# A change to a kernel

A Trainium2 kernel in raw Bass. Each change is traced through the code before it is run; then its result is given, and at the end why.

## The inputs

From the reference program:

~~~python
D_MODEL = 1024
BATCH = 1
SEQ = 1024
DEPTH = 1
PLE_DIM = 256
D_MIX = D_MODEL
GDN_HEADS = 4
GDN_DK = 128
GDN_DV = 128
GDN_QK_W = GDN_HEADS * GDN_DK
GDN_V_W = GDN_HEADS * GDN_DV
GDN_CONV = 4
GDN_CHUNK = 64
CONF_CH = D_MIX - GDN_V_W
CONF_WIDTH = 31
N_GROUPS = 8
EXPERTS_PER_GROUP = 8
N_EXPERTS = N_GROUPS * EXPERTS_PER_GROUP
TOP_K = 2
D_EXPERT = 256
MOE_BLOCK = 128
EPS = 1e-6
IN_COLS = 2 * GDN_QK_W + 2 * GDN_V_W + 2 * GDN_HEADS + 2 * CONF_CH
kernel_name = 'hybrid_gdn_conformer_hmoe_block'
_drawn_inputs = setup_inputs
def setup_inputs(seed: int = 0) -> dict:
    key = jax.random.key(seed)
    ks = jax.random.split(key, 24)
    f32 = jnp.float32
    def nrm(k, shape, scale):
        return jax.random.normal(k, shape, f32) * scale
    def gain(k, shape):
        return 1.0 + 0.05 * jax.random.normal(k, shape, f32)
    dt = jnp.exp(jax.random.uniform(ks[5], (DEPTH, GDN_HEADS), f32, np.log(1e-3), np.log(1e-1)))
    return {
        'x': nrm(ks[0], (BATCH, SEQ, D_MODEL), 1.0),
        'p': nrm(ks[1], (DEPTH, BATCH, SEQ, PLE_DIM), 1.0),
        'g_mix': gain(ks[2], (DEPTH, D_MODEL)),
        'w_in': nrm(ks[3], (DEPTH, D_MODEL, IN_COLS), D_MODEL ** -0.5),
        'w_conv_qkv': nrm(ks[4], (DEPTH, GDN_CONV, 2 * GDN_QK_W + GDN_V_W), GDN_CONV ** -0.5),
        'a_log': jnp.log(jax.random.uniform(ks[6], (DEPTH, GDN_HEADS), f32, 1.0, 16.0)),
        'dt_bias': dt + jnp.log(-jnp.expm1(-dt)),
        'g_gdn_out': gain(ks[7], (DEPTH, GDN_DV)),
        'b_glu': nrm(ks[8], (DEPTH, 2 * CONF_CH), 0.02),
        'w_conv_dw': nrm(ks[9], (DEPTH, CONF_WIDTH, CONF_CH), CONF_WIDTH ** -0.5),
        'b_conv_dw': nrm(ks[10], (DEPTH, CONF_CH), 0.02),
        'ln_conv_g': gain(ks[11], (DEPTH, CONF_CH)),
        'ln_conv_b': nrm(ks[12], (DEPTH, CONF_CH), 0.02),
        'w_out': nrm(ks[13], (DEPTH, D_MIX, D_MODEL), D_MIX ** -0.5),
        'g_moe': gain(ks[14], (DEPTH, D_MODEL)),
        'w_group_router': nrm(ks[15], (DEPTH, D_MODEL, N_GROUPS), D_MODEL ** -0.5),
        'w_expert_router': nrm(ks[16], (DEPTH, D_MODEL, N_EXPERTS), D_MODEL ** -0.5),
        'w_up': nrm(ks[17], (DEPTH, N_EXPERTS, D_MODEL, 2 * D_EXPERT), D_MODEL ** -0.5),
        'w_down': nrm(ks[18], (DEPTH, N_EXPERTS, D_EXPERT, D_MODEL), D_EXPERT ** -0.5),
        'g_ple': gain(ks[19], (DEPTH, D_MODEL)),
        'w_ple_gate': nrm(ks[20], (DEPTH, D_MODEL, D_MODEL), D_MODEL ** -0.5),
        'w_ple_proj': nrm(ks[21], (DEPTH, PLE_DIM, D_MODEL), PLE_DIM ** -0.5),
        'g_final': gain(ks[22], (D_MODEL,)),
    }
def setup_inputs(seed=0):
    import zlib
    import numpy as np
    out = dict(_drawn_inputs(seed))
    spreads = {}
    factors = {'b_glu': 3.714, 'ln_conv_b': 4.496, 'g_ple': 6.908}
    for name, (base, spread) in spreads.items():
        noise = np.random.default_rng([zlib.crc32(name.encode()), seed]).standard_normal(out[name].shape)
        drawn = base * np.exp(spread * noise) if base else spread * noise
        out[name] = __import__('jax').numpy.asarray(drawn.astype(out[name].dtype))
    for name, factor in factors.items():
        out[name] = (out[name] * factor).astype(out[name].dtype)
    return out
~~~

## The kernel

This version passes the check below. Parts that the changes do not touch are left out, as marked.

~~~python
from contextlib import ExitStack
import concourse.bass as bass
from concourse import mybir
P = 128
F32 = mybir.dt.float32
F32R = mybir.dt.float32r
F16 = mybir.dt.float16
BF16 = mybir.dt.bfloat16
I32 = mybir.dt.int32
ALU = mybir.AluOpType
ACT = mybir.ActivationFunctionType
AX = mybir.AxisListType
# ... lines 13 to 30 left out
def hybrid_block_kernel(nc, x, p, g_mix, w_in, w_conv_qkv, a_log, dt_bias, g_gdn_out, b_glu,
                        w_conv_dw, b_conv_dw, ln_conv_g, ln_conv_b, w_out, g_moe, w_group_router,
                        w_expert_router, w_up, w_down, g_ple, w_ple_gate, w_ple_proj, g_final, out):
    T, D = x.shape[1], x.shape[2]
    NT, NJ = T // P, D // P
    H, DK = a_log.shape[1], g_gdn_out.shape[1]
    QKV = w_conv_qkv.shape[2]
    NQ = QKV // P
    KQ = w_conv_qkv.shape[1]
    KC, CF = w_conv_dw.shape[1], w_conv_dw.shape[2]
# ... lines 41 to 45 left out
    NE = w_expert_router.shape[2]
    C = 64
    NOV = 2 * T // C
    NPR = NE // 2
    NIP = NPR + NOV + 1
    y_rows = nc.dram_tensor("y_rows", (2 * T, D), F32, kind="Internal").ap()
    top = ExitStack()
    G2 = range(2)
    def sb(name, shape, dt=F32, ctx=None):
        return (ctx or top).enter_context(nc.sbuf_tensor(name, shape, dt))
    def psum(name, shape, dt=F32, ctx=None):
        return (ctx or top).enter_context(nc.psum_tensor(name, shape, dt))
# ... lines 58 to 67 left out
    with top:
# ... lines 69 to 73 left out
        qkvT = sb("qkvT", [P, NQ, T], ctx=proj)
# ... lines 75 to 87 left out
        def at_right(name, shape, dt=F32):
            return tables.enter_context(nc.sbuf_tensor(name, shape, dt, side="right"))
# ... lines 90 to 102 left out
        def for_taps(name, shape, dt=F32):
            return taps_only.enter_context(nc.sbuf_tensor(name, shape, dt, side="right"))
# ... lines 105 to 139 left out
        a_sq, a_hi, a_wh, a_drain = (sem("act_" + n) for n in ("sq", "hi", "wh", "drain"))
        v_xn, v_lo, v_low, v_u, v_tap, v_conv = (sem("dve_" + n) for n in ("xn", "lo", "low", "u", "tap", "conv"))
# ... lines 142 to 150 left out
        with ExitStack() as c1:
            xs = qkvT[:, 0:NT, :]
# ... lines 153 to 186 left out
            def _(act):
# ... lines 188 to 190 left out
                for v in (b_glu, b_conv_dw, ln_conv_g, ln_conv_b, g_gdn_out):
                    n = v.shape[1] // P
# ... lines 193 to 200 left out
                def high(t):
                    act.wait_ge(p_T, t + 1)
                    nc.scalar.activation(n1[0][:, :, t * P:(t + 1) * P], ps_x[t % 2], ACT.Copy).then_inc(a_hi, 1)
                def vectors():
                    act.wait_ge(*p_steps.sem_at("vecs"))
                    nc.scalar.activation(vecT[:, 0, 0:KC * NC_], ps_v[:, 0, 0:KC * NC_], ACT.Copy)
                    nc.scalar.activation(vecT[:, 1, 0:RV], ps_v[:, 1, 0:RV], ACT.Copy).then_inc(*a_steps("vecs"))
                def w_high(b):
# ... lines 209 to 211 left out
                    nc.scalar.activation(wh[wslot(b)], wraw[b % 2][:], ACT.Copy).then_inc(a_wh, 1)
                def drain(b):
# ... lines 214 to 216 left out
                    for h in G2:
# ... lines 218 to 224 left out
                        elif kind[b] == "z":
                            nc.scalar.activation(zT[:, i, HF[h]], ps[:, h, :], ACT.Copy).then_inc(a_drain, 1)
                        else:
# ... lines 228 to 232 left out
                            nc.scalar.activation(cin[c][:, KQ - 1 + 512 * h:KQ - 1 + 512 * (h + 1)], ps[:, h, :],
                                                 ACT.Copy).then_inc(a_drain, 1)
                def decay_inputs():
                    act.wait_ge(*p_steps.sem_at("ba"))
                    nc.scalar.activation(ba[:], ps_ba[:, :, 2 * H:4 * H], ACT.Copy).then_inc(*a_steps("ba"))
# ... lines 238 to 270 left out
                nc.scalar.activation(wba[:, :, 0:2 * H], wbraw[:], ACT.Copy).then_inc(*a_steps("ba_hi"))
# ... lines 272 to 282 left out
            def _(pool):
# ... lines 284 to 298 left out
                for t in range(NT):
                    pool.wait_ge(a_sq, t + 1)
                    nc.gpsimd.tensor_scalar(ss[:, t:t + 1], ss[:, t:t + 1], 1.0 / D, EPS, ALU.mult, ALU.add).then_inc(*g_steps(f"ms{t}"))
# ... lines 302 to 326 left out
            def _(dve):
# ... lines 328 to 339 left out
                def low(t):
                    dve.wait_ge(a_hi, t + 1)
                    nc.vector.tensor_tensor(n1[1][:, :, t * P:(t + 1) * P], ps_x[t % 2],
                                            n1[0][:, :, t * P:(t + 1) * P].bitcast(F32), ALU.subtract).then_inc(v_lo, 1)
                def w_low(b):
                    dve.wait_ge(a_wh, b + 1)
                    nc.vector.tensor_tensor(wl[wslot(b)], wraw[b % 2][:], wh[wslot(b)].bitcast(F32),
                                            ALU.subtract).then_inc(v_low, 1)
# ... lines 348 to 368 left out
                nc.vector.tensor_tensor(wba[:, :, 2 * H:4 * H], wbraw[:], wba[:, :, 0:2 * H].bitcast(F32), ALU.subtract).then_inc(*v_steps("ba_lo"))
# ... lines 370 to 396 left out
                def conv(n):
                    dst = qkvT[:, n, :]
# ... lines 399 to 426 left out
                    dve.wait_ge(*v_steps.sem_at("sp"))
# ... lines 428 to 513 left out
            def _(pe):
# ... lines 515 to 518 left out
                def turn(t):
# ... lines 520 to 523 left out
                    for j in range(NJ):
                        last = nc.tensor.transpose(ps_x[t % 2][:, j, :], xn[t % 2][:, j:D:NJ], ident[:])
# ... lines 526 to 613 left out
        wo_raw = [qkvT[:, NT + s, :] for s in range(NWO)]
# ... lines 615 to 621 left out
        v_one = Steps(sem("dve_one"), ["ms", "rc", "bk"] + both("vb") + ["eq"] + both("c8", "cr") + ["ee"] + both("qk", "lt") + ["ec"] + elim)
# ... lines 623 to 629 left out
        with ExitStack() as c4:
            def two(name, shape=F4):
                return [sb(f"{name}_{g}", shape, ctx=c4) for g in G2]
# ... lines 633 to 674 left out
            def _(act):
                def turned(i, c):
                    n = "qkv".index(c)
                    for g in G2:
# ... lines 679 to 682 left out
                        nc.scalar.activation(qkvs[g][:, H * n:H * (n + 1), :], qkvT[:, H * n:H * (n + 1), tok(i, g)],
                                             ACT.Silu).then_inc(*a_one(f"sil{c}{g}"))
                def keys(i):
                    for g in G2:
# ... lines 687 to 689 left out
                        nc.scalar.activation(kt[i % 2][g][:], Bk[g][:], ACT.Copy).then_inc(*a_one(f"kt{g}"))
# ... lines 691 to 700 left out
                def blocks(i):
                    for g in G2:
# ... lines 703 to 705 left out
                        nc.scalar.activation(Y[g][:], A[g][0][:], ACT.Copy).then_inc(*a_one(f"y8{g}"))
                def kept(i, l):
                    for g in G2:
# ... lines 709 to 711 left out
                        if l < 6:
                            for c in CK:
                                last = nc.scalar.activation(U[g][c, :, c], A[g][1][c, :, c], ACT.Copy)
                            last.then_inc(*a_two(f"U{l}{g}"))
                        else:
                            nc.scalar.activation(U[g][CK[1], :, CK[0]], A[g][0][CK[1], :, CK[1]], ACT.Copy).then_inc(*a_two(f"U{l}{g}"))
                def corner(i):
                    for g in G2:
                        act.wait_ge(*p_two.sem_at(f"Y6{g}", i))
                        nc.scalar.activation(Y[g][CK[0], :, CK[1]], A[g][1][CK[0], :, CK[0]], ACT.Copy, scale=-1.0).then_inc(*a_two(f"Y6{g}"))
# ... lines 722 to 733 left out
                def solved(i, g):
# ... lines 735 to 739 left out
                    nc.scalar.activation(va[:], Bk[1][:], ACT.Copy).then_inc(*a_two(f"va{g}"))
# ... lines 741 to 884 left out
            def _(dve):
# ... lines 886 to 906 left out
                def corners(i):
                    for g in G2:
                        dve.wait_ge(*p_one.sem_at(f"KK{g}", i))
                        dve.wait_ge(*g_one.sem_at(f"d8{g}", i))
                        nc.vector.tensor_tensor(d8[g][:], Bk[2 + g][:], d8[g][:], ALU.mult).then_inc(*v_one(f"c8{g}"))
                    for g in G2:
                        dve.wait_ge(*v_one.sem_at(f"c8{g}", i))
# ... lines 914 to 937 left out
                def eliminate(i, columns):
                    for m in columns:
# ... lines 940 to 944 left out
                        nc.vector.tensor_tensor(X8[:, :, 0:m], X8[:, :, 0:m], tmp8[:, :, 0:m], ALU.subtract).then_inc(*v_one(f"ex{m}"))
                def level(i, l):
                    for g in G2:
                        dve.wait_ge(*p_two.sem_at(f"X{l}{g}", i))
                        for c in CK if l < 5 else CK[0:1]:
                            last = nc.vector.tensor_tensor(X[g][c, :, c], X[g][c, :, c], A[g][0][c, :, c], ALU.subtract)
                        last.then_inc(*v_two(f"X{l}{g}"))
                    for g in G2:
                        dve.wait_ge(*p_two.sem_at(f"Y{l}{g}", i))
                        for c in CK:
                            last = nc.vector.tensor_tensor(Y[g][c, :, c], Y[g][c, :, c], A[g][1][c, :, c], ALU.subtract)
# ... lines 956 to 969 left out
                def remainder(i, g):
# ... lines 971 to 975 left out
                    nc.vector.tensor_tensor(R[:], vb[i % 2][g][:], Bk[0][:], ALU.subtract).then_inc(*v_two(f"R{g}"))
# ... lines 977 to 1251 left out
        NG = w_group_router.shape[2]
        NR = NG + NE
        FE = w_down.shape[2]
        hres = qkvT[:, 0:NT, :]
        xn_rows = nc.dram_tensor("xn_rows", (T, D), F32, kind="Internal").ap()
# ... lines 1257 to 1283 left out
        with ExitStack() as c5:
            wo = [sb(f"wo_{n}", [P, NJ, D], F32R, c5) for n in ("hi", "lo")]
            mix = [[sb(f"mix_{n}{g}", [P, NJ, P], F32R, c5) for n in ("hi", "lo")] for g in G2]
            xr = [sb(f"xr{g}", [P, D], ctx=c5) for g in G2]
            xn2 = [sb(f"xn2{g}", [P, D], ctx=c5) for g in G2]
            xT = sb("xT", [P, NJ, P], ctx=c5)
            gB = sb("gB", [P, D], ctx=c5)
            wr = sb("wr", [P, NJ, NRP], ctx=c5)
            junk5 = sb("junk5", [P, D], BF16, c5)
# ... lines 1293 to 1317 left out
            def _(act):
# ... lines 1319 to 1322 left out
                def mix_high(t, g):
# ... lines 1324 to 1326 left out
                    nc.scalar.activation(mix[g][0][:, 0:H, :], zT[:, :, tok], ACT.Copy)
                    nc.scalar.activation(mix[g][0][:, H:NJ, :], convT[:, :, tok], ACT.Copy).then_inc(o_mh, 1)
                def channels(t):
# ... lines 1330 to 1332 left out
                    nc.scalar.activation(xT[:, 0:4, :], ps_T[:, 0:4, :], ACT.Copy)
                    nc.scalar.activation(xT[:, 4:8, :], ps_T[:, 4:8, :], ACT.Copy).then_inc(o_xT, 1)
                mix_high(0, 0)
                for j in range(NJ):
                    act.wait_ge(s_wo[j % NWO], 16 * (j // NWO + 2))
                    nc.scalar.activation(wo[0][:, j, :], wo_raw[j % NWO], ACT.Copy).then_inc(s_wo_hi, 1)
                def step(t, g, i, last):
# ... lines 1340 to 1345 left out
                    nc.scalar.activation(junk5[:].unsqueeze(1), tile(t), ACT.Square, scale=float(D) ** -0.5, accum_out=s1[g][:]).then_inc(o_sq, 1)
# ... lines 1347 to 1361 left out
            def _(dve):
                def mix_low(t, g):
                    dve.wait_ge(o_mh, t + 1)
                    tok = ds(t * P, P)
                    nc.vector.tensor_tensor(mix[g][1][:, 0:H, :], zT[:, :, tok], mix[g][0][:, 0:H, :].bitcast(F32), ALU.subtract)
                    nc.vector.tensor_tensor(mix[g][1][:, H:NJ, :], convT[:, :, tok], mix[g][0][:, H:NJ, :].bitcast(F32),
                                            ALU.subtract).then_inc(o_ml, 1)
# ... lines 1369 to 1372 left out
                for j in range(NJ):
                    dve.wait_ge(s_wo_hi, j + 1)
                    nc.vector.tensor_tensor(wo[1][:, j, :], wo_raw[j % NWO], wo[0][:, j, :].bitcast(F32), ALU.subtract).then_inc(s_wo_lo, 1)
# ... lines 1376 to 1446 left out
        NS = 2
# ... lines 1448 to 1451 left out
        def at_edge(name, shape, dt=F32):
            return edge.enter_context(nc.sbuf_tensor(name, shape, dt, side="right"))
        xg = [at_edge(f"xg{k}", [P, D]) for k in range(NS)]
        xg_x = at_edge("xg_x", [C, D])
# ... lines 1456 to 1472 left out
        with ExitStack() as c6:
# ... lines 1474 to 1501 left out
            def _(sp):
                for k in range(NS):
                    for c in G2:
                        fetch_up(sp, k, c, NPR * c + k)
                    for c in G2:
                        fetch_down(sp, k, c, NPR * c + k)
            @blk.vector
            def _(dve):
# ... lines 1510 to 1529 left out
                tt(t8["gd"][:], lgG, t1["gm"][:].to_broadcast(W8), ALU.subtract, "gd")
# ... lines 1531 to 1534 left out
                tt(t8["d"][:], t8["ing"][:], t1["m1"][:].to_broadcast(W8), ALU.subtract)
# ... lines 1536 to 1561 left out
                tt(ovs[:], cum[:], nex[:], ALU.subtract)
# ... lines 1563 to 1571 left out
                then(nc.vector.tensor_scalar(t2["up"][:], t2["ev"][:], NPR - 0.5, None, ALU.is_ge))
                then(nc.vector.scalar_tensor_tensor(t2["ep"][:], t2["up"][:], -float(NPR), t2["ev"][:], ALU.mult, ALU.add))
# ... lines 1574 to 1576 left out
                tt(t2["b"][:], t2["a"][:], t2["ep"][:], ALU.subtract)
                then(nc.vector.scalar_tensor_tensor(t2["c"][:], t2["b"][:], float(NPR - 1), t2["mp"][:], ALU.add, ALU.mult))
# ... lines 1579 to 1601 left out
            def _(pool):
# ... lines 1603 to 1615 left out
                for t in (xg[0], xg[1], xg_x):
# ... lines 1617 to 1621 left out
                for k in range(NS):
                    pool.wait_ge(s_idx, k + 1)
                    gather(xg[k][:], s_gat[k], gi[k][:, 0:1])
# ... lines 1625 to 1627 left out
                nc.scalar.activation(t8["ge"][:], t8["gd"][:], ACT.Exp).then_inc(s_ra, 1)
                act.wait_ge(s_rv, at["m2"])
                nc.scalar.activation(t1["ex"][:], t1["m2"][:], ACT.Exp).then_inc(s_ra, 1)
            @blk.tensor
            def _(pe):
                pe.wait_ge(s_iota, 9)
                pe.wait_ge(s_rv, at["ohs"])
                flat = ohs[:].rearrange("p t e -> p (t e)")
                for t in range(NT):
                    last = nc.tensor.matmul(ps_tot[:, 0:NE], on16[:], ohs[:, t, :], start=t == 0, stop=t == NT - 1)
                last.then_inc(s_rp, 1)
                earlier = ps_pre[:].rearrange("p t e -> p (t e)")
                nc.tensor.matmul(earlier, stri[:], flat, start=True, stop=False)
                for t in range(1, NT):
                    last = nc.tensor.matmul(earlier[:, NE * t:], on16[:], flat[:, :NE * (NT - t)], start=False, stop=t == NT - 1)
                last.then_inc(s_rp, 1)
                pe.wait_ge(s_rv, at["onehots"])
                for n in range(2 * NT):
                    last = nc.tensor.matmul(ps_tab[:, 0:NIP], sl16[:, n, :], it16[:, n, :], start=n == 0, stop=n == 2 * NT - 1)
                last.then_inc(s_rp, 1)
        wup_x = sb("wup_x", [P, NJ, 2 * FE], ctx=wring)
        wdn_x = sb("wdn_x", [P, NJF, D], ctx=wring)
        NWJ = NJ + p.shape[3] // P
# ... lines 1651 to 1664 stand in the diff
            j -= p.shape[3] // P
            return w_ple_gate[0, j * P:(j + 1) * P, :] if j >= 0 else w_ple_proj[0, p.shape[3] + j * P:p.shape[3] + (j + 1) * P, :]
        p_tok = p
        s_sto = [sem(f"s_sto{k}") for k in range(NS)]
        s_T, s_x0, s_x1, s_u, s_sil, s_h, s_hT, s_hx, s_d, s_y0, s_y1 = (
            sem("moe_" + n) for n in ("T", "x0", "x1", "u", "sil", "h", "hT", "hx", "d", "y0", "y1"))
        s_ogat, s_oup, s_odn, s_osto, s_oidx = (sem("over_" + n) for n in ("gat", "up", "dn", "sto", "idx"))
        s_oT, s_ox0, s_ox1, s_ou, s_osil, s_oh, s_ohT, s_ohx, s_od, s_oy0, s_oy1 = (
            sem("over_" + n) for n in ("T", "x0", "x1", "u", "sil", "h", "hT", "hx", "d", "y0", "y1"))
        PD = p.shape[3]
        NJP = PD // P
        s_gfin = sem("s_gfin")
        s_fy = [sem(f"s_fy{g}") for g in G2]
        s_fz = [sem(f"s_fz{g}") for g in G2]
        s_fp = [sem(f"s_fp{g}") for g in G2]
        yy = [convT[:, g, :] for g in G2]
        yz = [convT[:, 2 + g, :] for g in G2]
        pin = [sb(f"pin{g}", [P, PD], ctx=wgs) for g in G2]
        gP = zT[:, 2, :]
        gF = zT[:, 3, :]
# ... lines 1685 to 1690 stand in the diff
            xgT_x = sb("xgT_x", [P, NJ, C], ctx=c7)
            sil_x = sb("sil_x", [C, FE], ctx=c7)
            hb_x = sb("hb_x", [C, FE], ctx=c7)
            hT_x = sb("hT_x", [P, NJF, C], ctx=c7)
            ye_x = qkvT[0:C, NT + 1, :]
            si = [sb(f"si{k}", [P, 1], I32, c7) for k in range(NS)]
            xgT = [sb(f"xgT{k}", [P, NJ, P], ctx=c7) for k in range(NS)]
            sil = [sb(f"sil{k}", [P, FE], ctx=c7) for k in range(NS)]
            hb = [sb(f"hb{k}", [P, FE], ctx=c7) for k in range(NS)]
            hT = [sb(f"hT{k}", [P, NJF, P], ctx=c7) for k in range(NS)]
            ye = [qkvT[:, NT + 2 + k, :] for k in range(NS)]
            ps_x = [psum(f"ps_xg{h}", [P, NJ // 2, P], ctx=c7) for h in G2]
            ps_u = [psum(f"ps_u{k}", [P, 2 * FE], ctx=c7) for k in range(NS)]
            ps_h = psum("ps_hx", [P, NJF, 2 * P], ctx=c7)
            ps_y = psum("ps_y", [P, 2, 512], ctx=c7)
            blk = c7.enter_context(nc.Block())
            HJ = NJ // 2
# ... lines 1708 to 1714 stand in the diff
                return 32 * (i + 1)
            @blk.sync
            def _(sp):
                def fetch_over(v):
                    e = sp.value_load(eov[0:1, ds(v, 1)], min_val=0, max_val=NE - 1)
                    wait_alone(sp, s_od, v + 1)
                    sp.dma_start(wup_x[:], up_p[:, ds(e, 1), :, :]).then_inc(s_oup, 16)
                    sp.dma_start(wdn_x[:], dn_p[:, ds(e, 1), :, :]).then_inc(s_odn, 16)
                def fetch_pairs(first_, last_):
                    with sp.Fori(first_, last_) as i:
                        for k in range(NS):
                            p = NS * i + k
                            wait_alone(sp, s_u, p + 1)
                            for c in G2:
                                fetch_up(sp, k, c, ds(p + NS + NPR * c, 1))
                            wait_alone(sp, s_d, p + 1)
                            for c in G2:
                                fetch_down(sp, k, c, ds(p + NS + NPR * c, 1))
                n_over = sp.value_load(nov[0:1, 0:1], min_val=0, max_val=NOV)
                sp.sem_inc(s_od, 1)
                with sp.If(n_over > 0):
                    fetch_over(0)
                fetch_pairs(0, MID)
                with sp.If(n_over > 1):
# ... lines 1739 to 1745 stand in the diff
                        sp.wait_ge(s_T, NPR - NRAW + j + 1)
                    sp.dma_start(wg_raw[j % NRAW], wrow(j)).then_inc(s_wg[j % NRAW], 16)
                    if j == NAHEAD:
                        for g in G2:
                            sp.dma_start(pin[g][:], p_tok[0, 0, g * P:(g + 1) * P, :]).then_inc(s_fp[g], 16)
                    if j == NRAW:
# ... lines 1752 to 1762 stand in the diff
                    nc.gpsimd.tensor_copy(gi[k][:], gidx[:, p]).then_inc(s_idx, 1)
                    wait_alone(pool, s_idx, count)
                    gather(xg[k][:], s_gat[k], gi[k][:, 0:1])
                def scatter(k, p, count):
                    nc.gpsimd.tensor_copy(si[k][:], sidx[:, p]).then_inc(s_idx, 1)
                    wait_alone(pool, s_idx, count)
                    nc.gpsimd.indirect_dma_start(y_rows, bass.IndirectOffsetOnAxis(si[k][:, 0:1], 0), ye[k], None,
                                                 bounds_check=2 * T - 1, oob_is_err=False).then_inc(s_sto[k], 16)
                def turn(i, k):
                    p = NS * i + k
                    wait_alone(pool, s_T, p - NS + 1)
                    fetch_tokens(k, ds(p, 1), 2 * p - NS + 1)
                    wait_alone(pool, s_y0, p - NS + 1)
                    wait_alone(pool, s_y1, p - NS + 1)
                    scatter(k, ds(p - NS, 1), 2 * p - NS + 2)
                def over_tokens(v):
                    nc.gpsimd.tensor_copy(gi_x[:], gidx[0:C, ds(NPR + v, 1)]).then_inc(s_oidx, 1)
                    wait_alone(pool, s_oidx, 2 * v + 1)
                    gather(xg_x[:], s_ogat, gi_x[:, 0:1])
                over_tokens(0)
                with pool.Fori(1, MID + 1) as i:
                    for k in range(NS):
                        turn(i, k)
                n_over = pool.value_load(nov[0:1, 0:1], min_val=0, max_val=NOV)
                with pool.If(n_over > 0):
                    with pool.Fori(0, n_over) as v:
                        nc.gpsimd.tensor_copy(si_x[:], sidx[0:C, ds(NPR + v, 1)]).then_inc(s_oidx, 1)
# ... lines 1790 to 1796 left out
                with pool.Fori(MID + 1, NIT) as i:
                    for k in range(NS):
                        turn(i, k)
                for k in range(NS):
                    p = NPR - NS + k
                    pool.wait_ge(s_y0, p + 1)
                    pool.wait_ge(s_y1, p + 1)
                    scatter(k, slice(p, p + 1), 2 * NPR - NS + k + 1)
            @blk.scalar
            def _(act):
                def tokens(k, p):
                    act.wait_ge(s_T, p + 1)
                    nc.scalar.activation(xgT[k][:, 0:HJ, :], ps_x[0][:], ACT.Copy).then_inc(s_x0, 1)
                def silu(k, p, rows=slice(0, P)):
                    act.wait_ge(s_u, p + 1)
                    nc.scalar.activation(sil[k][rows], ps_u[k][rows, 0:FE], ACT.Silu).then_inc(s_sil, 1)
                def result(k, p, free, rows=slice(0, P)):
                    act.wait_ge(s_d, p + 1)
                    if free is not None:
                        act.wait_ge(s_sto[k], free)
                    nc.scalar.activation(ye[k][rows, HF[0]], ps_y[rows, 0, :], ACT.Copy).then_inc(s_y0, 1)
                def pair(i, k, last=False):
                    p = NS * i + k
                    silu(k, p)
# ... lines 1821 to 1829 stand in the diff
                with act.Fori(1, MID) as i:
                    for k in range(NS):
                        pair(i, k)
                n_over = act.value_load(nov[0:1, 0:1], min_val=0, max_val=NOV)
                with act.If(n_over > 0):
                    with act.Fori(0, n_over) as v:
                        act.wait_ge(s_oT, v + 1)
                        nc.scalar.activation(xgT_x[:, 0:HJ, :], ps_x[0][:, :, 0:C], ACT.Copy).then_inc(s_ox0, 1)
                        act.wait_ge(s_ou, v + 1)
                        nc.scalar.activation(sil_x[:], ps_u[0][HC[0], 0:FE], ACT.Silu).then_inc(s_osil, 1)
                        act.wait_ge(s_od, v + 2)
                        nc.scalar.activation(ye_x[:, HF[0]], ps_y[HC[0], 0, :], ACT.Copy).then_inc(s_oy0, 1)
                with act.Fori(MID, NIT - 1) as i:
                    for k in range(NS):
                        pair(i, k)
                i, p = NIT - 1, NPR - NS
                silu(0, p)
                tokens(1, p + 1)
# ... lines 1848 to 1859 stand in the diff
                    dve.wait_ge(s_T, p + 1)
                    nc.vector.tensor_copy(xgT[k][:, HJ:NJ, :], ps_x[1][:]).then_inc(s_x1, 1)
                def hidden(k, p, rows=slice(0, P)):
                    dve.wait_ge(s_sil, p + 1)
                    if not first(p, NS):
                        dve.wait_ge(s_hT, p - NS + 1)
                    nc.vector.tensor_tensor(hb[k][rows], sil[k][rows], ps_u[k][rows, FE:2 * FE], ALU.mult).then_inc(s_h, 1)
                def hidden_turned(k, p):
                    dve.wait_ge(s_hT, p + 1)
                    if not first(p, NS):
                        dve.wait_ge(s_d, p - NS + 1)
                    nc.vector.tensor_copy(hT[k][:], ps_h[:, :, 0:P]).then_inc(s_hx, 1)
                def result(k, p, free, rows=slice(0, P)):
                    dve.wait_ge(s_d, p + 1)
                    if free is not None:
                        dve.wait_ge(s_sto[k], free)
                    nc.vector.tensor_copy(ye[k][rows, HF[1]], ps_y[rows, 1, :]).then_inc(s_y1, 1)
                def pair(i, k, last=False):
                    p = NS * i + k
                    hidden(k, p)
                    if not last:
# ... lines 1881 to 1889 stand in the diff
                with dve.Fori(1, MID) as i:
                    for k in range(NS):
                        pair(i, k)
                n_over = dve.value_load(nov[0:1, 0:1], min_val=0, max_val=NOV)
                with dve.If(n_over > 0):
                    with dve.Fori(0, n_over) as v:
                        dve.wait_ge(s_oT, v + 1)
                        nc.vector.tensor_copy(xgT_x[:, HJ:NJ, :], ps_x[1][:, :, 0:C]).then_inc(s_ox1, 1)
                        dve.wait_ge(s_osil, v + 1)
                        nc.vector.tensor_tensor(hb_x[:], sil_x[:], ps_u[0][HC[0], FE:2 * FE], ALU.mult).then_inc(s_oh, 1)
                        dve.wait_ge(s_ohT, v + 1)
                        nc.vector.tensor_copy(hT_x[:], ps_h[:, :, 0:C]).then_inc(s_ohx, 1)
                        dve.wait_ge(s_od, v + 2)
                        nc.vector.tensor_copy(ye_x[:, HF[1]], ps_y[HC[0], 1, :]).then_inc(s_oy1, 1)
                with dve.Fori(MID, NIT - 1) as i:
                    for k in range(NS):
                        pair(i, k)
                i, p = NIT - 1, NPR - NS
                hidden(0, p)
                tokens(1, p + 1)
                hidden_turned(0, p)
# ... lines 1911 to 1923 stand in the diff
                    pe.wait_ge(s_gat[k], arrived)
                    if not first(p, 1):
                        pe.wait_ge(s_x0, p)
                        pe.wait_ge(s_x1, p)
                    for j in range(NJ):
                        last = nc.tensor.transpose(ps_x[j // HJ][:, j % HJ, :], xg[k][:, j:D:NJ], ident[:])
                    last.then_inc(s_T, 1)
                def up(k, p, there, halves=G2):
                    pe.wait_ge(s_x0, p + 1)
                    pe.wait_ge(s_x1, p + 1)
                    pe.wait_ge(s_up[k], there)
                    if not first(p, NS):
                        pe.wait_ge(s_h, p - NS + 1)
                    for j in range(NJ):
                        for c in halves:
                            last = nc.tensor.matmul(ps_u[k][HC[c], :], xgT[k][:, j, HC[c]], wup[k][c][:, j, :],
                                                    start=j == 0, stop=j == NJ - 1)
                    last.then_inc(s_u, 1)
                def turn_hidden(k, p):
                    pe.wait_ge(s_h, p + 1)
                    if not first(p, 1):
                        pe.wait_ge(s_hx, p)
                    for f in range(NJF):
                        last = nc.tensor.transpose(ps_h[:, f, 0:P], hb[k][:, f:FE:NJF], ident[:])
                    last.then_inc(s_hT, 1)
                def down(k, p, there, halves=G2):
# ... lines 1950 to 1959 left out
                    last.then_inc(s_d, 1)
# ... lines 1961 to 1967 left out
                def over(v):
# ... lines 1969 to 1971 left out
                    for j in range(NJ):
                        last = nc.tensor.transpose(ps_x[j // HJ][:, j % HJ, 0:C], xg_x[:, j:D:NJ], ident[0:C, 0:C])
# ... lines 1974 to 1994 left out
                turn_tokens(0, 0, 16)
                for k in range(NS):
                    pair(0, k)
                with pe.Fori(1, MID) as i:
                    for k in range(NS):
                        pair(i, k)
                n_over = pe.value_load(nov[0:1, 0:1], min_val=0, max_val=NOV)
                with pe.If(n_over > 0):
                    with pe.Fori(0, n_over) as v:
                        over(v)
                with pe.Fori(MID, NIT - 1) as i:
                    for k in range(NS):
                        pair(i, k)
                for k in range(NS):
                    pair(NIT - 1, k, k == NS - 1)
        f_y1, f_y2, f_sqa, f_msa, f_rsa, f_hn, f_T, f_hi, f_lo = (sem("fin_" + n) for n in ("y1", "y2", "sqa", "msa", "rsa", "hn", "T", "hi", "lo"))
        f_Tp, f_phi, f_plo = (sem("fin_" + n) for n in ("Tp", "phi", "plo"))
        f_pp, f_g0, f_g1, f_sg0, f_sg1, f_m0, f_m1, f_h3 = (sem("fin_" + n) for n in ("pp", "g0", "g1", "sg0", "sg1", "m0", "m1", "h3"))
        f_sqb, f_msb, f_rsb, f_out = (sem("fin_" + n) for n in ("sqb", "msb", "rsb", "out"))
        s_fo = [sem(f"s_fo{g}") for g in G2]
        edge.close()
        with ExitStack() as c8:
# ... lines 2017 to 2024 stand in the diff
            ps_p = psum("ps_pp", [P, 2, 512], ctx=c8)
            ps_h = psum("ps_hT", [P, NJ, P], ctx=c8)
            ps_q = psum("ps_pT", [P, 512], ctx=c8)
            blk = c8.enter_context(nc.Block())
            pq = ps_q[:, 0:PD].rearrange("p (j c) -> p j c", j=NJP)
            @blk.sync
            def _(sp):
                def step(t, g, i, last):
                    if last_pair(t):
                        sp.wait_ge(f_out, t + 1)
                    else:
                        wait_alone(sp, f_y2, t + 1)
                        fetch_rows(sp, t + 2, g)
                        wait_alone(sp, f_T, t + 1)
# ... lines 2039 to 2044 stand in the diff
            @blk.scalar
            def _(act):
                def square(t, g, n):
                    nc.scalar.activation(junk8[n][:].unsqueeze(1), tile(t), ACT.Square, scale=float(D) ** -0.5,
                                         accum_out=s8[n][g][:]).then_inc((f_sqa, f_sqb)[n], 1)
                def square_ahead(t, g):
                    if not early(t, 1):
                        act.wait_ge(f_sqa, t)
                    wait_alone(act, f_y2, t + 1)
                    square(t, g, 0)
                def high(t, g):
                    act.wait_ge(f_T, t + 1)
                    if not early(t, 2):
                        act.wait_ge(f_g1, t - 1)
                    if not early(t, 1):
                        nc.scalar.activation(px[g][0][:], pq, ACT.Copy)
# ... lines 2061 to 2066 stand in the diff
                def step(t, g, i, last):
                    act.wait_ge(f_g0, t + 1)
                    nc.scalar.activation(hn[g][:, HF[0]], ps_g[:, 0, :], ACT.Sigmoid).then_inc(f_sg0, 1)
                    if not last:
                        high(t + 1, 1 - g)
                    act.wait_ge(f_g1, t + 1)
                    nc.scalar.activation(hn[g][:, HF[1]], ps_g[:, 1, :], ACT.Sigmoid).then_inc(f_sg1, 1)
                    if not early(t, 1):
                        act.wait_ge(f_sqb, t)
                    wait_alone(act, f_h3, t + 1)
                    square(t, g, 1)
                    if not last_pair(t):
                        square_ahead(t + 2, g)
                over_tiles(act, step)
            @blk.gpsimd
            def _(pool):
                def root(t, g, n):
                    ms, rs = (f_msa, f_msb)[n], (f_rsa, f_rsb)[n]
                    pool.wait_ge((f_sqa, f_sqb)[n], t + 1)
                    nc.gpsimd.tensor_tensor(s8[n][g][:], s8[n][g][:], eps1[:], ALU.add).then_inc(ms, 1)
                    pool.wait_ge(ms, t + 1)
                    nc.gpsimd.tensor_tensor(r8[n][g][:], s8[n][g][:], mh1[:], ALU.pow).then_inc(rs, 1)
                root(0, 0, 0)
                root(1, 1, 0)
                def step(t, g, i, last):
                    root(t, g, 1)
                    if not last_pair(t):
                        root(t + 2, g, 0)
                over_tiles(pool, step)
            @blk.vector
            def _(dve):
                def add_experts(t, g, i):
                    def gate(k):
                        return gates[:, ds(t, 1), k:k + 1].squeeze(1)
                    dve.wait_ge(s_fy[g], 16 + 16 * i)
                    nc.vector.scalar_tensor_tensor(tile(t), yy[g].unsqueeze(1), gate(0), tile(t), ALU.mult, ALU.add).then_inc(f_y1, 1)
                    dve.wait_ge(s_fz[g], 16 + 16 * i)
                    dve.wait_ge(f_y1, t + 1)
                    nc.vector.scalar_tensor_tensor(tile(t), yz[g].unsqueeze(1), gate(1), tile(t), ALU.mult, ALU.add).then_inc(f_y2, 1)
                def scale(t, g):
                    dve.wait_ge(f_rsa, t + 1)
                    nc.vector.scalar_tensor_tensor(hn[g][:].unsqueeze(1), tile(t), r8[0][g][:], gP.unsqueeze(1), ALU.mult, ALU.mult).then_inc(f_hn, 1)
                def low(t, g):
                    dve.wait_ge(f_hi, t + 1)
                    if not early(t, 1):
                        nc.vector.tensor_tensor(px[g][1][:], pq, px[g][0][:].bitcast(F32), ALU.subtract)
# ... lines 2113 to 2118 stand in the diff
                scale(0, 0)
                low(0, 0)
                def step(t, g, i, last):
                    if not last:
                        scale(t + 1, 1 - g)
                    def half(h):
                        dve.wait_ge(f_pp, t + 1)
                        dve.wait_ge((f_sg0, f_sg1)[h], t + 1)
                        nc.vector.tensor_tensor(hn[g][:, HF[h]], hn[g][:, HF[h]], ps_p[:, h, :], ALU.mult).then_inc((f_m0, f_m1)[h], 1)
                    half(0)
                    if not last:
                        low(t + 1, 1 - g)
                    half(1)
                    dve.wait_ge(f_m1, t + 1)
                    nc.vector.tensor_tensor(tile(t), tile(t), hn[g][:].unsqueeze(1), ALU.add).then_inc(f_h3, 1)
                    if not last_pair(t):
                        add_experts(t + 2, g, i + 1)
                    dve.wait_ge(f_rsb, t + 1)
                    if not early(t, 2):
                        dve.wait_ge(s_fo[g], 16 * i)
                    nc.vector.scalar_tensor_tensor(ho[g].unsqueeze(1), tile(t), r8[1][g][:], gF.unsqueeze(1), ALU.mult, ALU.mult).then_inc(f_out, 1)
                over_tiles(dve, step)
            @blk.tensor
            def _(pe):
                def turn_p(g):
                    for j in range(NJP):
# ... lines 2145 to 2155 left out
                def product(ps, x_, j0, n, h, done):
                    for j in range(n):
                        last = mm3(ps[:, h, :], [x_[0][:, j, :], x_[1][:, j, :]],
                                   [wg[0][j0 + j][:, HF[h]], wg[1][j0 + j][:, HF[h]]], j == 0, j == n - 1)
# ... lines 2160 to 2164 left out
                product(ps_p, px[0], 0, NJP, 0, None)
                product(ps_p, px[0], 0, NJP, 1, f_pp)
                transposes(0, 0, 0)
                def step(t, g, i, last):
                    pe.wait_ge(f_lo, t + 1)
                    if not early(t, 1):
                        pe.wait_ge(f_m0, t)
                        product(ps_p, px[g], 0, NJP, 0, None)
                        pe.wait_ge(f_m1, t)
                        product(ps_p, px[g], 0, NJP, 1, f_pp)
                    product(ps_g, hx[g], NJP, NJ, 0, f_g0)
                    if not last:
                        transposes(t + 1, 1 - g, i + g)
                    product(ps_g, hx[g], NJP, NJ, 1, f_g1)
                over_tiles(pe, step)
        wgs.close()
# ... lines 2181 to 2185 left out
def kernel(**inputs):
# ... lines 2187 to 2192 left out
    for name in INS:
        a = _np.ascontiguousarray(inputs[name])
        arrays[f"in_{name}_dram"] = a
        args.append(nc.dram_tensor(f"in_{name}_dram", a.shape, _mybir.dt.from_np(a.dtype), kind="ExternalInput").ap())
    shape = tuple(inputs["x"].shape)
    out = nc.dram_tensor("out_dram", shape, _mybir.dt.float32, kind="ExternalOutput").ap()
# ... lines 2199 to 2201 left out
~~~

## The check

Each version is built for the chip and then run in the instruction-level simulator with its race detector on. The run must end, and the outputs must be finite and agree with the reference within bounds. A version can fail by a data race, a semaphore race, a deadlock, NaN or inf, wrong values, a read of memory that it has not written, or a refusal by the build. The simulator fills memory that was never written with NaN and refuses most reads of bytes that still belong to an earlier tile. The race detector takes semaphore waits and drains, with what follows from them, as order. Queue order serves between TensorE's matmuls and transposes, except in the row-tile case below; on another engine it does not order a compute instruction's write after an earlier compute instruction's read, whatever the distance. It also counts as data races, when nothing orders them, two engines on one PSUM bank and 32-partition quadrant, reads included; two matmuls from different row tiles of one tiling mode into one bank and quadrant; and two Pool instructions in which different Q7 cores both read or both write the same 16 partitions, the cores being counted from each operand's start partition. A wait on an engine's compute instruction covers its earlier compute instructions. Most reads of SBUF or PSUM bytes last written under another tensor's name are refused, padding included.

## Change 1, to the kernel above

~~~diff
--- before.py
+++ after.py
@@ -1651,14 +1651,15 @@
         NRAW, NAHEAD = 4, 2
         s_wg = [sem(f"s_wg{s}") for s in range(NRAW)]
         s_wg_hi, s_wg_lo = sem("s_wg_hi"), sem("s_wg_lo")
-        N_X, N_0 = 3, 7
+        N_X, N_0, N_E = 3, 7, 5
         wring.close()
         wgs = ExitStack()
         def pieces(first_, last_):
             return {j: [sb(f"wg{j}_{n}", [P, D], F32R, wgs) for n in ("hi", "lo")] for j in range(first_, last_)}
         homes = pieces(N_X, N_0)
         homes.update(pieces(N_0, NWJ))
-        sb("wg_skip", [P, 2 * D], ctx=wgs)
+        px = [[sb(f"px_{n}{g}", [P, p.shape[3] // P, P], F32R, wgs) for n in ("hi", "lo")] for g in G2]
+        junk8 = [sb(f"junk8{n}", [P, D], BF16, ctx=wgs) for n in "ab"]
         homes.update(pieces(0, N_X))
         wg = [[homes[j][n][:] for j in range(NWJ)] for n in G2]
         def wrow(j):
@@ -1685,6 +1686,13 @@
         def fetch_rows(sp, t, g):
             for y, k, there in ((yy[g], 0, s_fy[g]), (yz[g], 1, s_fz[g])):
                 sp.dma_start(y.unsqueeze(1), y_rows[ds(k * T + t * P, P), :].unsqueeze(1)).then_inc(there, 16)
+        wg_raw = [qkvT[:, NT, :], qkvT[:, NT + 1, :], xg[0][:], xg[1][:]]
+        def weights_high(j):
+            nc.scalar.wait_ge(s_wg[j % NRAW], 16 * (j // NRAW + 1))
+            nc.scalar.activation(wg[0][j], wg_raw[j % NRAW], ACT.Copy).then_inc(s_wg_hi, 1)
+        def weights_low(j):
+            nc.vector.wait_ge(s_wg_hi, j + 1)
+            nc.vector.tensor_tensor(wg[1][j], wg_raw[j % NRAW], wg[0][j].bitcast(F32), ALU.subtract).then_inc(s_wg_lo, 1)
         with ExitStack() as c7:
             gi_x = sb("gi_x", [C, 1], I32, c7)
             si_x = sb("si_x", [C, 1], I32, c7)
@@ -1708,7 +1716,6 @@
             HC = [slice(0, C), slice(C, P)]
             NIT = NPR // NS
             MID = NIT // 2
-            wg_raw = [qkvT[:, NT, :], qkvT[:, NT + 1, :], xg[0][:], xg[1][:]]
             def first(p, n):
                 return isinstance(p, int) and p < n
             def landed(i):
@@ -1739,7 +1746,7 @@
                     with sp.Fori(1, n_over) as v:
                         fetch_over(v)
                 fetch_pairs(MID, NIT - 1)
-                for j in range(NWJ):
+                for j in range(N_E):
                     if j >= NRAW:
                         sp.wait_ge(s_wg_lo, j - NRAW + 1)
                     elif j >= NAHEAD:
@@ -1752,11 +1759,6 @@
                         sp.wait_ge(s_d, NPR - 1)
                         sp.dma_start(gP, g_ple.partition_broadcast(P)).then_inc(s_gfin, 16)
                         sp.dma_start(gF, g_final.unsqueeze(0).partition_broadcast(P)).then_inc(s_gfin, 16)
-                for k in range(NS):
-                    sp.wait_ge(s_sto[k], 16 * NIT)
-                sp.wait_ge(s_d, NPR)
-                for g in G2:
-                    fetch_rows(sp, g, g)
             @blk.gpsimd
             def _(pool):
                 def fetch_tokens(k, p, count):
@@ -1821,9 +1823,6 @@
                     if not last:
                         tokens(1 - k, p + 1)
                     result(k, p, None if isinstance(i, int) and i == 0 else 16 * i)
-                def weights_high(j):
-                    act.wait_ge(s_wg[j % NRAW], 16 * (j // NRAW + 1))
-                    nc.scalar.activation(wg[0][j], wg_raw[j % NRAW], ACT.Copy).then_inc(s_wg_hi, 1)
                 tokens(0, 0)
                 for k in range(NS):
                     pair(0, k)
@@ -1848,12 +1847,10 @@
                 for j in range(0, 2):
                     weights_high(j)
                 result(0, p, 16 * i)
-                for j in range(2, N_X + 2):
+                silu(1, p + 1)
+                for j in range(2, N_E):
                     weights_high(j)
-                silu(1, p + 1)
                 result(1, p + 1, 16 * i)
-                for j in range(N_X + 2, NWJ):
-                    weights_high(j)
             @blk.vector
             def _(dve):
                 def tokens(k, p):
@@ -1881,9 +1878,6 @@
                         tokens(1 - k, p + 1)
                     hidden_turned(k, p)
                     result(k, p, None if isinstance(i, int) and i == 0 else 16 * i)
-                def weights_low(j):
-                    dve.wait_ge(s_wg_hi, j + 1)
-                    nc.vector.tensor_tensor(wg[1][j], wg_raw[j % NRAW], wg[0][j].bitcast(F32), ALU.subtract).then_inc(s_wg_lo, 1)
                 tokens(0, 0)
                 for k in range(NS):
                     pair(0, k)
@@ -1911,13 +1905,11 @@
                 for j in range(0, 2):
                     weights_low(j)
                 result(0, p, 16 * i)
-                for j in range(2, N_X + 2):
-                    weights_low(j)
                 hidden(1, p + 1)
                 hidden_turned(1, p + 1)
+                for j in range(2, N_E):
+                    weights_low(j)
                 result(1, p + 1, 16 * i)
-                for j in range(N_X + 2, NWJ):
-                    weights_low(j)
             @blk.tensor
             def _(pe):
                 def turn_tokens(k, p, arrived):
@@ -2017,8 +2009,6 @@
             hn = [sb(f"hn{g}", [P, D], ctx=c8) for g in G2]
             ho = [zT[:, g, :] for g in G2]
             hx = [[sb(f"hx_{n}{g}", [P, NJ, P], F32R, c8) for n in ("hi", "lo")] for g in G2]
-            px = [[sb(f"px_{n}{g}", [P, NJP, P], F32R, c8) for n in ("hi", "lo")] for g in G2]
-            junk8 = [sb(f"junk8{n}", [P, D], BF16, ctx=c8) for n in "ab"]
             s8 = [[sb(f"s8{n}{g}", [P, 1], ctx=c8) for g in G2] for n in "ab"]
             r8 = [[sb(f"r8{n}{g}", [P, 1], ctx=c8) for g in G2] for n in "ab"]
             ps_g = psum("ps_gate", [P, 2, 512], ctx=c8)
@@ -2039,6 +2029,13 @@
                         sp.dma_start(pin[g][:], p[0, 0, ds((t + 2) * P, P), :]).then_inc(s_fp[g], 16)
                         wait_alone(sp, f_out, t + 1)
                     sp.dma_start(out[0, ds(t * P, P), :], ho[g]).then_inc(s_fo[g], 16)
+                for j in range(N_E, NWJ):
+                    sp.wait_ge(s_wg_lo, j - NRAW + 1)
+                    sp.dma_start(wg_raw[j % NRAW], wrow(j)).then_inc(s_wg[j % NRAW], 16)
+                for k in range(NS):
+                    sp.wait_ge(s_sto[k], 16 * NIT)
+                for g in G2:
+                    fetch_rows(sp, g, g)
                 over_tiles(sp, step)
                 for g in G2:
                     sp.wait_ge(s_fo[g], 16 * NT // 2)
@@ -2061,6 +2058,8 @@
                     nc.scalar.activation(hx[g][0][:], ps_h[:], ACT.Copy).then_inc(f_hi, 1)
                 act.wait_ge(f_Tp, 1)
                 nc.scalar.activation(px[0][0][:], pq, ACT.Copy).then_inc(f_phi, 1)
+                for j in range(N_E, NWJ):
+                    weights_high(j)
                 square_ahead(0, 0)
                 square_ahead(1, 1)
                 high(0, 0)
@@ -2113,6 +2112,8 @@
                     nc.vector.tensor_tensor(hx[g][1][:], ps_h[:], hx[g][0][:].bitcast(F32), ALU.subtract).then_inc(f_lo, 1)
                 dve.wait_ge(f_phi, 1)
                 nc.vector.tensor_tensor(px[0][1][:], pq, px[0][0][:].bitcast(F32), ALU.subtract).then_inc(f_plo, 1)
+                for j in range(N_E, NWJ):
+                    weights_low(j)
                 add_experts(0, 0, 0)
                 add_experts(1, 1, 0)
                 dve.wait_ge(s_gfin, 32)
~~~

### Trace

1. The diff, hunk by hunk.
- `N_E = 5` is added. `wg_skip` is replaced by `px` (four F32R tensors) and `junk8` (two BF16) in `wgs`.
- `wg_raw`, `weights_high` and `weights_low` move to outer scope, with waits through `nc.scalar` and `nc.vector`.
- The inner `wg_raw` goes.
- SP in c7 loads rows 0..4 only.
- SP in c7 loses the `s_sto` waits, the `s_d >= NPR` wait and `fetch_rows`.
- ACT's tail in c7 puts `silu(1, p + 1)` before rows 2..4 and drops rows 5..9. DVE does the same with `hidden`/`hidden_turned`.
- c8 no longer allocates `px` and `junk8`.
- In c8, SP loads rows 5..9, waits on `s_sto` and fetches rows. ACT and DVE split rows 5..9 before `square_ahead` and `add_experts`.

2. Do the addresses in `wgs` shift? `wg_skip` had 2 * 1024 * 4 = 8192 bytes. `px` has 4 tensors of 2 * 128 * 4 = 1024 bytes, so 4096; `junk8` has 2 * 1024 * 2 = 4096. The sum is 8192, all multiples of 1024. `pieces(0, N_X)` and `pin` therefore keep their places, and c8 shrinks by 8 KiB.

3. Are `px` and `junk8` written before they are read under their names? `px[0][0]` is written whole by `nc.scalar.activation(px[0][0][:], pq, ACT.Copy)`, and `px[0][1]` by DVE after `f_phi`. `junk8` is only an activation output. All these accesses lie in c8's block, after c7's block has closed, so no expert matmul of c7 shares time with them. The operands are SBUF as before.

4. Names: `wrow` uses the kernel's `p`; c7's `p = ...` lines are local to their functions. `wg_raw` needs `qkvT`, `NT` and `xg`, all defined earlier. Waits through `nc.scalar` go on the same engine stream as the activations. Nothing is unresolved.

5. c7, SP. Rows 0 and 1 go without a wait. Row 2 waits `s_T >= 32 - 4 + 3 = 31`, so pair 30 has left `xg[0]`. Row 3 waits 32, so pair 31 has left `xg[1]`. Row 4 waits `s_wg_lo >= 1`. The `j == NAHEAD` pins (2) and the `j == NRAW` gains (4) are still inside `range(5)`.

6. c7, does the new order deadlock? ACT: `silu(0,30)`, `tokens(1,31)`, rows 0 and 1, `result(0)`, `silu(1,31)` on `s_u >= 32`, rows 2..4, `result(1)` on `s_d >= 32`. DVE: rows 0 and 1, `result(0)`, `hidden(1)` on `s_sil >= 32`, `hidden_turned(1)`, rows 2..4, `result(1)`. ACT's `silu` needs only PE's `up`, which needs tokens already copied. DVE's `hidden` needs that `silu`. PE's `down` needs `s_hx`, issued before DVE's rows. Row 4's load needs DVE's row 0, earlier still. There is no cycle.

7. Homes of rows 3 and 4: they lie at the start of the closed ring; where `wup` sits is in lines left out. Before the change these rows followed `silu(0, p)` (`s_u >= 31`); they now follow `s_u >= 32`, which is stronger. Rows 5..9 now come after c7's block instead of inside it, stronger too.

8. Row loop in c8. `s_wg_lo` starts at 5.
- Row 5 waits 2, row 6 waits 3, row 7 waits 4, row 8 waits 5: all met.
- Row 9 waits 6, which DVE's row 5 gives.
- Each names the row four earlier, which used the same slot, and DVE's low split follows ACT's read through `s_wg_hi >= j + 1`. The slot is free of both readers.
- Counts: row 5 waits `s_wg[1] >= 32`, row 7 `s_wg[3] >= 32`, row 8 `s_wg[0] >= 48`, row 9 `s_wg[1] >= 48`. Row 9's DMA is issued only after row 5 was consumed, so two loads never share a semaphore in flight.

9. Could c8's start hang? ACT reaches row 5 after `f_Tp`, which PE gives from `pin`, loaded in c7. DVE reaches it after `f_phi`. SP's row 9 needs DVE's row 5. Then SP waits `s_sto[k] >= 16 * 16 = 256`, with all scatters issued in c7, and fetches the rows. ACT's `square_ahead` and DVE's `add_experts` come after the splits, so nothing earlier needs `fetch_rows`.

10. Rows 6 and 7 use `xg[0]` and `xg[1]` after `edge.close()`. Do c8's tensors take those bytes? The total cannot be formed, since persistent tensors are in lines left out. Suppose `hx` did overlap. DMA writes `xg` whole, and both reads use the name `xg`. The first `hn` write, `scale(0, 0)`, waits `f_rsa`, behind `f_sqa`, behind ACT's `f_y2` wait. `f_y2` comes from `add_experts`, after DVE's row 9, and a wait on an engine's compute instruction covers its earlier compute instructions. `hx` follows `f_T`, which follows `hn`. Every overlapping write would therefore be ordered after the last `xg` read, DVE's own reads included, and `hn`/`hx` are read only after being written.

11. Removed waits. `s_d >= NPR` guarded the fetch into `convT`. ACT's and DVE's `result(1, ...)` both wait `s_d >= 32` before c7's block ends, and SP fetches in the next block. That closes it.

12. The `s_sto` wait also kept `si[k]` (c7 memory) and `ye` stable until the last scatters had finished. The Trainium skill states that a DMA's data has landed only at its full semaphore count. Does c8 overwrite `si` early? Counting in c7's order, `si` sits about 4.6 KiB in, inside `hn1`. All `hn` and `hx` writes follow `f_y2`, which follows `s_fy`, whose DMA SP issued after both `s_sto` waits. ACT's and DVE's earlier writes go only to `px` and `wg`. `s8` and `r8` lie past 24 KiB and are written after the same chain. `ye` is `qkvT` rows NT+2 and NT+3; the raw slots are NT and NT+1. No race remains.

13. Does PE see complete weights? `px[0]` products use rows 0 and 1, done in c7. Gate products use rows 2..9 after `pe.wait_ge(f_lo, t + 1)`. `f_lo` comes from DVE's `low(0, 0)`, after its row 9, which waited `s_wg_hi >= 10`. High and low halves are both covered.

14. `s_fy` and `s_fz` counts: the two initial fetches are still the first 16 on each, so `16 + 16 * i` is unchanged. Arithmetic is unchanged as well, so values should match.

15. Weighing: no fault was found. The riskiest accesses are the reads of closed `xg` in c8 and the late `s_sto` waits, and `wait_alone(act, f_y2, t + 1)` with the `s_fy` chain closes both. The forecast is a pass, with the unseen allocation as the residual doubt.

Verdict before the run: it passes the check (chance of passing: 86 in 100).

### Result

The version passed the check. It also gave the right result on a Trainium2 chip.

## Why change 1 passed

A near version failed with a data race:

~~~text
RaceCondition: Single-core race (core 0)
WRITE(px_lo0) without proper synchronization with prior op WRITE(xg1) that updates s_wg3 to 32, but this WRITE only waited on s_wg3 >= 16. The prior op is SDMA packets on HWDGE queue of SP (qSPDynamicHW) engines 0,1,2,3,4,5,6,7,8,9,10,11,12,13,14,15 (#201 on engine 0).
Prior Instruction I-7546 :  SP DMACopy wait:S[s_wg_lo]>=4 out=[dt.float32@xg1_set:[[1024, 128], [1, 1024]]] in=[dt.float32@in_w_ple_gate_dram_set+655360:[[1024, 128], [1, 1024]]] queue=qSPDynamicHW mode=Copy oob_is_err=True cce_op=AluOpType.bypass single_packet=False ant_dge_precooked=True  update:S[s_wg3]+=16
[cut]
~~~

From that version to this one:

~~~diff
--- before.py
+++ after.py
@@ -1659,5 +1659,6 @@
         homes = pieces(N_X, N_0)
         homes.update(pieces(N_0, NWJ))
-        sb("wg_skip", [P, 2 * D], ctx=wgs)
+        px = [[sb(f"px_{n}{g}", [P, p.shape[3] // P, P], F32R, wgs) for n in ("hi", "lo")] for g in G2]
+        junk8 = [sb(f"junk8{n}", [P, D], BF16, ctx=wgs) for n in "ab"]
         homes.update(pieces(0, N_X))
         wg = [[homes[j][n][:] for j in range(NWJ)] for n in G2]
@@ -2009,6 +2010,4 @@
             ho = [zT[:, g, :] for g in G2]
             hx = [[sb(f"hx_{n}{g}", [P, NJ, P], F32R, c8) for n in ("hi", "lo")] for g in G2]
-            px = [[sb(f"px_{n}{g}", [P, NJP, P], F32R, c8) for n in ("hi", "lo")] for g in G2]
-            junk8 = [sb(f"junk8{n}", [P, D], BF16, ctx=c8) for n in "ab"]
             s8 = [[sb(f"s8{n}{g}", [P, 1], ctx=c8) for g in G2] for n in "ab"]
             r8 = [[sb(f"r8{n}{g}", [P, 1], ctx=c8) for g in G2] for n in "ab"]
~~~

The change leaves rows 5 to 9 to the last block. SP still loads them into `wg_raw = [qkvT[:, NT, :], qkvT[:, NT + 1, :], xg[0][:], xg[1][:]]` after `edge.close()`, so new tensors may take `xg`'s bytes.

Row 7's load goes out at once. It waits `s_wg_lo >= 4`, and five rows are already split. The earliest writes beside it are the `px[0]` copies. DVE's `nc.vector.tensor_tensor(px[0][1][:], pq, ...)` waits only `f_phi` and stands before `for j in range(N_E, NWJ): weights_low(j)`.

In the near version `px` came from `c8`. The message names `px_lo0` against the load of `xg1` that takes `s_wg3` to 32, the writer having seen only 16; row 3's split accounts for that 16. Here the `px` and `junk8` lines in `wgs` fill exactly `wg_skip`'s 8192 bytes, away from `xg`.

`hn` and `hx` stay in `c8`. Their first writes come behind `f_rsa`, `f_sqa` and `f_y2`, and so after DVE's row 9.

The rule comes from the check and the message: a compute write that comes after a DMA's load into the same bytes must be ordered after that DMA's full increment, by waits or drains or what follows from them.

The trace in hindsight. Steps 2 and 10 decided it: the 8192-byte replacement and the `f_y2` chain. Yet step 10 tests only `hn` and `hx` against `xg`, and step 15 says that the chain "closes both"; neither says that the `px[0]` writes run before it, so only their home in `wgs` protects them. Steps 7 and 10 depended on allocations that are left out, step 11's "guarded the fetch into `convT`" on lines left out, and steps 10, 12 and 15 on `wait_alone`, which is not printed. The result settles the doubts over the overlap and over the later `s_sto` waits for the simulator's run.

To carry over. When loads into a closed tensor are moved into a later block, check each tensor that this block writes before the loads are consumed: give it other bytes, or a wait that covers the load's full count and the reads of what it loaded.
